# Winograd MLP section: storage for the token-side operand sums moved from the `t2` tag to the hidden-activation tag `hS`

A Trainium2 kernel in Tile, reviewed for correctness before it was run.

## The reference

~~~python
import math
import jax, jax.numpy as jnp
from jax import lax
import numpy as np
D_MODEL = 2048
BATCH = 1
SEQ = 256
DEPTH = 2
CHUNK = 64
Q_BLOCK = 128
N_MIXERS = 2
N_A = (DEPTH + 1) // 2
N_B = DEPTH // 2
SB_HEADS = 16
SB_HEAD_DIM = D_MODEL // SB_HEADS
SB_IN = 3 * SB_HEADS * SB_HEAD_DIM
DSA_HEADS = 16
DSA_KV_HEADS = 4
DSA_GROUP = DSA_HEADS // DSA_KV_HEADS
DSA_HEAD_DIM = D_MODEL // DSA_HEADS
IDX_HEADS = 16
IDX_HEAD_DIM = 64
IDX_TOPK_MAX = 256
DSA_SIZES = (DSA_HEADS * DSA_HEAD_DIM,
             DSA_KV_HEADS * DSA_HEAD_DIM,
             DSA_KV_HEADS * DSA_HEAD_DIM,
             IDX_HEADS * IDX_HEAD_DIM,
             IDX_HEAD_DIM,
             IDX_HEADS)
DSA_IN = sum(DSA_SIZES)
REL_BUCKETS = 32
REL_MAX_DIST = 128
D_FF = 4 * D_MODEL
RMS_EPS = 1e-6
kernel_name = "hybrid_stickbreak_dsa_streaming_trunk"
def rms_norm(x, g):
    xf = x.astype(jnp.float32)
    y = xf * lax.rsqrt(jnp.mean(xf * xf, axis=-1, keepdims=True) + RMS_EPS)
    return (y * g.astype(jnp.float32)).astype(x.dtype)
def t5_bucket(rel):
    half = REL_BUCKETS // 2
    max_exact = half // 2
    n = jnp.abs(rel)
    nf = jnp.maximum(n, max_exact).astype(jnp.float32)
    large = max_exact + (jnp.log(nf / max_exact) / math.log(REL_MAX_DIST / max_exact)
                         * (half - max_exact)).astype(jnp.int32)
    large = jnp.minimum(large, half - 1)
    return jnp.where(rel > 0, half, 0) + jnp.where(n < max_exact, n, large)
def stick_breaking_mixer(h, w_in, w_out):
    b, s, _ = h.shape
    q, k, v = jnp.split(h @ w_in, 3, axis=-1)
    q = q.reshape(b, s, SB_HEADS, SB_HEAD_DIM)
    k = k.reshape(b, s, SB_HEADS, SB_HEAD_DIM)
    v = v.reshape(b, s, SB_HEADS, SB_HEAD_DIM)
    scale = SB_HEAD_DIM ** -0.5
    outs = []
    for i in range(s // Q_BLOCK):
        q0 = i * Q_BLOCK
        q1 = q0 + Q_BLOCK
        z = jnp.einsum('bqhd,bkhd->bhqk', q[:, q0:q1], k[:, :q1],
                       preferred_element_type=jnp.float32) * scale
        t_pos = q0 + jnp.arange(Q_BLOCK)[:, None]
        s_pos = jnp.arange(q1)[None, :]
        causal = s_pos < t_pos
        log_1mb = jnp.where(causal, jax.nn.log_sigmoid(-z), 0.0)
        tail = lax.cumsum(log_1mb, axis=3, reverse=True) - log_1mb
        a = jnp.where(causal, jnp.exp(jax.nn.log_sigmoid(z) + tail), 0.0)
        outs.append(jnp.einsum('bhqk,bkhd->bqhd', a.astype(v.dtype), v[:, :q1]))
    o = jnp.concatenate(outs, axis=1).reshape(b, s, SB_HEADS * SB_HEAD_DIM)
    return o @ w_out
def dsa_mixer(h, w_in, w_out, q_gain, k_gain, rel_bias):
    b, s, _ = h.shape
    topk = min(IDX_TOPK_MAX, s // 4)
    splits = np.cumsum(DSA_SIZES)[:-1].tolist()
    q, k, v, qi, ki, wi = jnp.split(h @ w_in, splits, axis=-1)
    q = rms_norm(q.reshape(b, s, DSA_HEADS, DSA_HEAD_DIM), q_gain)
    k = rms_norm(k.reshape(b, s, DSA_KV_HEADS, DSA_HEAD_DIM), k_gain)
    v = v.reshape(b, s, DSA_KV_HEADS, DSA_HEAD_DIM)
    qi = qi.reshape(b, s, IDX_HEADS, IDX_HEAD_DIM)
    wi = wi.astype(jnp.float32) * IDX_HEADS ** -0.5
    idx_scale = IDX_HEAD_DIM ** -0.5
    att_scale = DSA_HEAD_DIM ** -0.5
    gather = jax.vmap(lambda arr, ind: arr[ind])
    outs = []
    for i in range(s // Q_BLOCK):
        q0 = i * Q_BLOCK
        q1 = q0 + Q_BLOCK
        t_pos = q0 + jnp.arange(Q_BLOCK)
        chunk_end = (t_pos // CHUNK + 1) * CHUNK
        admiss = jnp.arange(q1)[None, :] < chunk_end[:, None]
        dots = jnp.einsum('bqhd,bkd->bqhk', qi[:, q0:q1], ki[:, :q1],
                          preferred_element_type=jnp.float32) * idx_scale
        score = jnp.einsum('bqh,bqhk->bqk', wi[:, q0:q1], jax.nn.relu(dots))
        score = jnp.where(admiss[None], score, -jnp.inf)
        kb = min(topk, q1)
        _, sel = lax.top_k(score, kb)
        valid = sel < chunk_end[None, :, None]
        k_sel = gather(k[:, :q1], sel)
        v_sel = gather(v[:, :q1], sel)
        qg = q[:, q0:q1].reshape(b, Q_BLOCK, DSA_KV_HEADS, DSA_GROUP, DSA_HEAD_DIM)
        logits = jnp.einsum('bqngd,bqjnd->bqngj', qg, k_sel,
                            preferred_element_type=jnp.float32) * att_scale
        bias = rel_bias[:, t5_bucket(sel - t_pos[None, :, None])]
        bias = bias.reshape(DSA_KV_HEADS, DSA_GROUP, b, Q_BLOCK, kb).transpose(2, 3, 0, 1, 4)
        logits = jnp.where(valid[:, :, None, None, :], logits + bias.astype(jnp.float32), -jnp.inf)
        p = jax.nn.softmax(logits, axis=-1)
        o = jnp.einsum('bqngj,bqjnd->bqngd', p.astype(v.dtype), v_sel)
        outs.append(o.reshape(b, Q_BLOCK, DSA_HEADS * DSA_HEAD_DIM))
    o = jnp.concatenate(outs, axis=1)
    return o @ w_out
def setup_inputs(seed: int = 0) -> dict:
    key = jax.random.key(seed)
    ks = jax.random.split(key, 13)
    f32 = jnp.float32
    d_in = D_MODEL ** -0.5
    return {
        "x": jax.random.normal(ks[0], (BATCH, SEQ, D_MODEL), f32),
        "norm_mix": 1.0 + 0.02 * jax.random.normal(ks[1], (DEPTH, D_MODEL), f32),
        "w_in_a": jax.random.normal(ks[2], (N_A, D_MODEL, SB_IN), f32) * d_in,
        "w_out_a": jax.random.normal(ks[3], (N_A, SB_HEADS * SB_HEAD_DIM, D_MODEL), f32) * (SB_HEADS * SB_HEAD_DIM) ** -0.5,
        "w_in_b": jax.random.normal(ks[4], (N_B, D_MODEL, DSA_IN), f32) * d_in,
        "w_out_b": jax.random.normal(ks[5], (N_B, DSA_HEADS * DSA_HEAD_DIM, D_MODEL), f32) * (DSA_HEADS * DSA_HEAD_DIM) ** -0.5,
        "q_norm_b": 1.0 + 0.02 * jax.random.normal(ks[6], (N_B, DSA_HEAD_DIM), f32),
        "k_norm_b": 1.0 + 0.02 * jax.random.normal(ks[7], (N_B, DSA_HEAD_DIM), f32),
        "rel_bias": 0.5 * jax.random.normal(ks[8], (DSA_HEADS, REL_BUCKETS), f32),
        "norm_mlp": 1.0 + 0.02 * jax.random.normal(ks[9], (DEPTH, D_MODEL), f32),
        "w_up": jax.random.normal(ks[10], (DEPTH, D_MODEL, D_FF), f32) * d_in,
        "w_down": jax.random.normal(ks[11], (DEPTH, D_FF, D_MODEL), f32) * D_FF ** -0.5,
    }
def reference(x, norm_mix, w_in_a, w_out_a, w_in_b, w_out_b, q_norm_b, k_norm_b,
              rel_bias, norm_mlp, w_up, w_down):
    for i in range(DEPTH):
        h = rms_norm(x, norm_mix[i])
        j = i // N_MIXERS
        if i % N_MIXERS == 0:
            x = x + stick_breaking_mixer(h, w_in_a[j], w_out_a[j])
        else:
            x = x + dsa_mixer(h, w_in_b[j], w_out_b[j], q_norm_b[j], k_norm_b[j], rel_bias)
        h = rms_norm(x, norm_mlp[i])
        x = x + jnp.square(jax.nn.relu(h @ w_up[i])) @ w_down[i]
    return x
_drawn_inputs = setup_inputs
def setup_inputs(seed=0):
    import zlib
    import numpy as np
    out = dict(_drawn_inputs(seed))
    spreads = {}
    factors = {'q_norm_b': 8.0, 'k_norm_b': 8.0}
    for name, (base, spread) in spreads.items():
        noise = np.random.default_rng([zlib.crc32(name.encode()), seed]).standard_normal(out[name].shape)
        drawn = base * np.exp(spread * noise) if base else spread * noise
        out[name] = __import__('jax').numpy.asarray(drawn.astype(out[name].dtype))
    for name, factor in factors.items():
        out[name] = (out[name] * factor).astype(out[name].dtype)
    return out
~~~

## The kernel before

This version deadlocked:

~~~text
DeadlockException: Deadlock detected!
Tile t2_3607 (needed by I-3608, InstTensorTensor from kernel.py::251) is waiting for a slot of tag 't2' (without tag= or offset=, a tile's tag is its name) of pool 'section128' (bufs=4); all of that tag's slots are held by t2_3526, t2_3528, t2_3531, t2_3553.
Tile wraw_3796 (needed by I-3797, InstDMACopy from kernel.py::770) is waiting for a slot of tag 'wraw' (without tag= or offset=, a tile's tag is its name) of pool 'wpool' (bufs=5); all of that tag's slots are held by wraw_3428, wraw_3581, wraw_3690, wraw_3711, wraw_3767.
Tile sraw_3834 (needed by I-3835, InstDMACopy from kernel.py::770) is waiting for a slot of tag 'sraw' (without tag= or offset=, a tile's tag is its name) of pool 'section128' (bufs=4); all of that tag's slots are held by sraw_3462, sraw_3627, sraw_3722, sraw_3724.
Tile w_3831 (needed by I-3832, InstActivation from kernel.py::77) is waiting for a slot of tag 'w' (without tag= or offset=, a tile's tag is its name) of pool 'wpool' (bufs=3); all of that tag's slots are held by w_3751, w_3804, w_3815.
If the tiles on a line above must be live at the same time, raise bufs= for their tag or give some of them another tag.
  line 847, in kernel: with tile.TileContext(nc, schedule_with_timeline_sim=True) as tc:
~~~

Parts that the change does not touch are left out, as marked.

~~~python
from contextlib import ExitStack
import concourse.bass as bass
import concourse.tile as tile
from concourse import mybir
from concourse.masks import make_identity
from concourse._compat import with_exitstack
F32 = mybir.dt.float32
F32R = mybir.dt.float32r
BF16 = mybir.dt.bfloat16
AF = mybir.ActivationFunctionType
OP = mybir.AluOpType
AX = mybir.AxisListType
PSUM = bass.MemoryType.PSUM
P = 128
D = 2048
S = 256
KT = D // P
HEADS = 16
KV = 4
GRP = HEADS // KV
IDX_D = 64
FF = 4 * D
CHUNK = 64
TOPK = 64
EPS = 1e-6
SCALE = P ** -0.5
NEG = -1e38
TAKEN = -3e38
OFF = -1e30
BUCKET_FROM = list(range(8)) + [8, 12, 16, 23, 32, 46, 64, 91]
REL = 383
STEPS = ((3, 5, 9, 11), (3, 5, 9, 11))
WT = 1024
KB = WT // 512
KA = WT // 256
QB = KT // KB
QA = KT // KA
RAW = 5
LEAD = 2
PINNED = 16
HK = KT // 2
LASTF = 7
SPAN = (9, 2, 5)
EARLY = 5
RAWS = {"wraw": RAW, "sraw": 4}
BANK = 128
SHIFT = 8
class Raw:
    def __init__(self, src, a, b, tag="wraw"):
        self.src, self.a, self.b, self.tag, self.last, self.ap = src, a, b, tag, None, None
class Item:
    def __init__(self, raws, a, b, mm, moving=False, source=None):
        self.raws, self.a, self.b, self.mm, self.moving, self.post = raws, a, b, mm, moving, []
        self.source = source or (lambda: raws[0].ap)
def plain(src, a, b, mm, moving=False):
    return Item([Raw(src, a, b)], a, b, mm, moving)
@with_exitstack
def trunk(ctx, tc, x, norm_mix, w_in_a, w_out_a, w_in_b, w_out_b, q_norm_b, k_norm_b, rel_bias,
          norm_mlp, w_up, w_down, out):
    nc = tc.nc
    x, out = x[0], out[0]
    w_in_a, w_out_a, w_in_b, w_out_b = w_in_a[0], w_out_a[0], w_in_b[0], w_out_b[0]
    consts = ctx.enter_context(tc.tile_pool(name="consts", bufs=1))
    wpool = ctx.enter_context(tc.tile_pool(name="wpool", bufs=3))
    tmp = ctx.enter_context(tc.tile_pool(name="tmp", bufs=2))
    accp = ctx.enter_context(tc.tile_pool(name="accp", bufs=3, space=PSUM))
    auxp = ctx.enter_context(tc.tile_pool(name="auxp", bufs=2, space=PSUM))
    drp = ctx.enter_context(tc.tile_pool(name="drp", bufs=1, space=bass.MemoryType.DRAM))
    opening = tc.tile_pool(name="opening", bufs=1, reuse_waits="tile")
    early = opening.__enter__()
    act, dve, pool, pe = nc.scalar, nc.vector, nc.gpsimd, nc.tensor
    pinned = [True]
    def pin(ins):
        if pinned[0]:
            tc.keep_in_program_order(ins)
    def copy(o, i, scale=1.0):
        pin(act.activation(o, i, AF.Copy, scale=scale))
    consts.tile([P, 96], F32, name="pad")
    tmp.tile([P, 24], F32, name="pad", bufs=1)
    graw = early.tile([98, P], F32, name="graw")
    nc.scalar.dma_start(graw[0:32, :], norm_mix.rearrange("l (k p) -> (l k) p", p=P))
    act.preload_act_table_set("natural_log_exp_and_others")
    ident = consts.tile([P, P], F32, name="ident")
    make_identity(nc, ident)
    onesf = early.tile([P, P], F32, name="onesf")
    pool.memset(onesf, 1.0)
    tri = early.tile([P, P], F32R, name="tri")
    trif = early.tile([P, P], F32, name="trif")
    pool.affine_select(out=trif, in_=onesf, pattern=[[-1, P]], compare_op=OP.is_ge, fill=0.0,
                       base=0, channel_multiplier=1)
    dve.tensor_copy(tri, trif)
    ones = early.tile([P, P], F32R, name="ones")
    dve.tensor_copy(ones, onesf)
    xs = consts.tile([P, 2, D], F32, name="xs")
    xT = consts.tile([P, KT, 2, S], F32R, name="xT")
    ss = consts.tile([P, 2, 4], F32, name="ss")
    rs = consts.tile([P, 2], F32, name="rs")
    gains = consts.tile([P, 98], F32, name="gains")
    wide = {}
    def load_x(lo, hi):
        pin(nc.sync.dma_start(xs[:, :, lo:hi], x[:, lo:hi].rearrange("(t p) d -> p t d", p=P)))
    def turn_gains(lo, hi):
        ps = auxp.tile([P, 512], F32, name="aux")
        pin(pe.transpose(ps[:, lo:hi], graw[lo:hi, :], ident[lo:hi, lo:hi]))
        pin(dve.tensor_copy(gains[:, lo:hi], ps[:, lo:hi]))
    def more_gains():
        pin(nc.sync.dma_start(graw[64:96, :], norm_mlp.rearrange("l (k p) -> (l k) p", p=P)))
        pin(nc.sync.dma_start(graw[96:97, :], q_norm_b))
        pin(nc.sync.dma_start(graw[97:98, :], k_norm_b))
    def prep(c, col, squares=True, halves=(0, 1)):
        block = [xs[:, t, c * 512:(c + 1) * 512] for t in range(2)]
        if col >= 64:
            for t in range(2):
                even = tmp.tile([P, 2, S], F32, name="jc").rearrange("p a b -> p (a b)")
                copy(even, block[t], scale=rs[:, t:t + 1])
                block[t] = even
        for h in halves:
            ps = auxp.tile([P, 2, S], F32, name="aux")
            for j in range(2):
                kt = 4 * c + 2 * h + j
                ks = slice((2 * h + j) * P, (2 * h + j + 1) * P)
                for t in range(2):
                    pin(pe.transpose(ps[:, j, t * P:(t + 1) * P], block[t][:, ks], ident))
            for j in range(2):
                kt = 4 * c + 2 * h + j
                g = gains[:, col + kt:col + kt + 1]
                copy(xT[:, kt, 0, :], ps[:, j, :], scale=g)
                pin(dve.scalar_tensor_tensor(xT[:, kt, 1, :], ps[:, j, :], g,
                                             xT[:, kt, 0, :].bitcast(F32), op0=OP.mult,
                                             op1=OP.subtract))
        if squares:
            for t in range(2):
                square(c, t)
    def square(c, t):
        junk = tmp.tile([P, 512], BF16, name="junk", bufs=1)
        pin(act.activation(junk, xs[:, t, c * 512:(c + 1) * 512], AF.Square,
                           accum_out=ss[:, t, c:c + 1]))
    def rsqrt(o, m, n):
        y = tmp.tile([P, 8], F32, name="rs_y")
        z = tmp.tile([P, 8], F32, name="rs_z")
        act.activation(y[:, :n], m, AF.Ln)
        act.activation(y[:, :n], y[:, :n], AF.Exp, scale=-0.5)
        dve.tensor_mul(z[:, :n], y[:, :n], y[:, :n])
        dve.tensor_mul(z[:, :n], z[:, :n], m)
        dve.tensor_scalar(z[:, :n], z[:, :n], -0.5, 1.5, op0=OP.mult, op1=OP.add)
        dve.tensor_mul(o, y[:, :n], z[:, :n])
    def row_scale():
        m = tmp.tile([P, 2], F32, name="rs_m")
        dve.tensor_reduce(m, ss, axis=AX.X, op=OP.add)
        dve.tensor_scalar(m, m, 1.0 / D, EPS, op0=OP.mult, op1=OP.add)
        rsqrt(rs, m, 2)
    def row_scale_wide():
        ps = auxp.tile([P, 512], F32, name="aux")
        for t in range(2):
            pe.transpose(ps[:, t * P:(t + 1) * P], rs[:, t:t + 1].to_broadcast([P, P]), ident)
        dve.tensor_copy(wide["RS"], ps[:, :S])
    accs = {}
    def rows(w, r0, nr, c0, ncol):
        return w[r0:r0 + nr, c0:c0 + ncol].rearrange("(a p) c -> p a c", p=P)
    def tokens_out(items, key, w, r0, c0, lhs, q, done, n=KT, apart=False):
        def mm(wh, wl):
            if q == 0 and apart:
                accs[key] = [auxp.tile([P, 512], F32, name="aux") for _ in range(2)]
            elif q == 0:
                acc = accp.tile([P, 2, 512], F32, name="acc")
                accs[key] = [acc[:, t, :] for t in range(2)]
            acc = accs[key]
            for t in range(2):
                for j in range(KB):
                    k = KB * q + j
                    ts = slice(t * P, (t + 1) * P)
                    pin(pe.matmul(acc[t], lhs(k, 0, ts), wh[:, j, :], start=(k == 0), stop=False))
                    pin(pe.matmul(acc[t], lhs(k, 0, ts), wl[:, j, :], start=False, stop=False))
                    pin(pe.matmul(acc[t], lhs(k, 1, ts), wh[:, j, :], start=False,
                                  stop=(k == n - 1)))
        it = plain(rows(w, r0 + KB * P * q, KB * P, c0, 512), KB, 512, mm, True)
        if q == n // KB - 1:
            it.post.append(lambda: done(accs.pop(key)))
        items.append(it)
    def of(x):
        return lambda k, part, ts: x()[:, k, part, ts]
    def feats_out(items, key, w, c0, q, done):
        def mm(wh, wl):
            if q == 0:
                accs[key] = accp.tile([P, 2, 512], F32, name="acc")
            acc = accs[key]
            for j in range(KA):
                k = KA * q + j
                for m in range(2):
                    ms = slice(m * P, (m + 1) * P)
                    pe.matmul(acc[:, m, :], wh[:, j, ms], xT[:, k, :, :], start=(k == 0), stop=False)
                    pe.matmul(acc[:, m, 0:S], wl[:, j, ms], xT[:, k, 0, :], start=False,
                              stop=(k == KT - 1))
        it = plain(rows(w, KA * P * q, KA * P, c0, 256), KA, 256, mm)
        if q == QA - 1:
            it.post.append(lambda: done(accs.pop(key)))
        items.append(it)
    def joined(acc):
        c = tmp.tile([P, 2, S], F32, name="jc")
        u = tmp.tile([P, 2, S], F32, name="ju")
        copy(c, acc[:, :, S:])
        dve.tensor_add(u, acc[:, :, :S], c)
        return u
    def add_residual(c, next_col, acc, scale=None):
        for t in range(2):
            xc = xs[:, t, c * 512:(c + 1) * 512]
            if scale is None:
                dve.tensor_add(xc, acc[t], xc)
            else:
                dve.scalar_tensor_tensor(xc, acc[t], scale[:, t:t + 1], xc,
                                         op0=OP.mult, op1=OP.add)
        if next_col is not None:
            prep(c, next_col)
    def side_by_side(n, parts, m=2, late=0):
        return ([(g, q) for q in range(parts - late) for g in range(m)]
                + [(g, q) for g in range(m) for q in range(parts - late, parts)]
                + [(g, q) for g in range(m, n) for q in range(parts)])
    def out_proj(items, w, L, next_col, m):
        for g, q in side_by_side(4, QB, m, 2):
            tokens_out(items, ("wo", g), w, 0, 512 * g, of(L), q,
                       lambda acc, g=g: add_residual(g, next_col, acc))
    def mlp(l, next_col):
        sec = {}
        def begin(pl):
            sec["pool"] = pl
            sec["xS"] = pl.tile([P, 4, HK, 2, P], F32R, name="xS", bufs=1)
        def stats():
            back = tmp.tile([P, 2], F32, name="back")
            dve.reciprocal(back, rs)
            row_scale()
            sec["rs2"] = tmp.tile([P, 2], F32, name="rs2")
            dve.tensor_mul(sec["rs2"], rs, back)
            dve.tensor_mul(sec["rs2"], sec["rs2"], sec["rs2"])
        def temp(name="t2", bufs=4):
            return sec["pool"].tile([P, WT], F32, name=name, bufs=bufs)
        def whole(b, half):
            t = sec["a", half] = temp().rearrange("p (k t) -> p k t", k=4)
            ks = slice(HK * half + 4 * b, HK * half + 4 * b + 4)
            dve.tensor_add(t, xT[:, ks, 0, :].bitcast(F32), xT[:, ks, 1, :].bitcast(F32))
        def mixed(b, n):
            a11, a21 = sec["a", 0][:, :, :P], sec["a", 0][:, :, P:]
            a12, a22 = sec["a", 1][:, :, :P], sec["a", 1][:, :, P:]
            if n % 2 == 0:
                sec["d", n // 2] = temp().rearrange("p (n k t) -> p n k t", n=2, k=4)
            d = lambda m: sec["d", m // 2][:, m % 2]
            if n == 0:
                dve.tensor_sub(d(0), a21, a22)
            elif n == 1:
                dve.tensor_sub(d(1), d(0), a11)
            elif n == 2:
                dve.tensor_sub(d(2), a11, a21)
            else:
                dve.tensor_add(d(3), a12, d(1))
        def parted(b, m):
            d, x = sec["d", m], sec["xS"][:, 2 * m:2 * m + 2, 4 * b:4 * b + 4]
            for n in range(2):
                copy(x[:, n, :, 0, :], d[:, n])
            for n in range(2):
                dve.tensor_sub(x[:, n, :, 1, :], d[:, n], x[:, n, :, 0, :].bitcast(F32))
        def forms():
            out = []
            for b in range(2):
                out += [lambda b=b: whole(b, 0), lambda b=b: whole(b, 1)]
                out += [lambda b=b, n=n: mixed(b, n) for n in range(4)]
                out += [lambda b=b: parted(b, 0), lambda b=b: parted(b, 1)]
            return out
        def square_up(c):
            act.activation(c, c, AF.Relu)
            act.activation(c, c, AF.Square)
        def up_done(h, s, acc):
            u = joined(acc)
            square_up(u)
            hi = h()[:, 2 * s:2 * s + 2, 0, :]
            copy(hi, u)
            dve.tensor_sub(h()[:, 2 * s:2 * s + 2, 1, :], u, hi.bitcast(F32))
        def h_tile(f):
            if f not in sec:
                sec[f] = sec["pool"].tile([P, HK, 2, S], F32R, name="hS", bufs=2)
            return sec[f]
        def up():
            its = []
            for s, q in side_by_side(4, QA):
                feats_out(its, ("up", s), w_up[l], 256 * s, q,
                          lambda acc, s=s: up_done(lambda: h_tile(0), s, acc))
            return its
        def seven(f, c0):
            g, w = {}, w_up[l]
            quarter = lambda k, t: lambda kt, part: xT[:, HK * k + kt, part, t * P:(t + 1) * P]
            summed = lambda n: lambda kt, part: sec["xS"][:, n, kt, part, :]
            def block(k, n, s, tag):
                return Raw(rows(w, 1024 * k + 256 * s, 256, c0 + 512 * n, 512), KB, 512, tag)
            def item(raws, bank, x, s, source, opens=True):
                def mm(wh, wl):
                    acc = bank()
                    on = dict(skip_group_check=not opens)
                    for j in range(KB):
                        k = KB * s + j
                        pe.matmul(acc, x(k, 0), wh[:, j, :], start=opens and k == 0, stop=False, **on)
                        pe.matmul(acc, x(k, 0), wl[:, j, :], start=False, stop=False, **on)
                        pe.matmul(acc, x(k, 1), wh[:, j, :], start=False, stop=k == HK - 1, **on)
                return Item(raws, KB, 512, mm, True, source)
            def pair(n):
                def bank():
                    if "pair" not in g:
                        g["pair"] = accp.tile([P, 2, 512], F32, name="acc")
                    return g["pair"][:, n, :]
                return bank
            def single(name):
                def bank():
                    if name not in g:
                        g[name] = auxp.tile([P, 512], F32, name="aux")
                    return g[name]
                return bank
            first, second = [], []
            for s in range(HK // KB):
                b11, b12 = block(0, 0, s, "wraw"), block(0, 1, s, "sraw")
                b21, b22 = block(1, 0, s, "sraw"), block(1, 1, s, "sraw")
                def sums(s=s, b11=b11, b12=b12, b22=b22):
                    t = g["t", s] = temp().rearrange("p (a b) -> p a b", a=KB)
                    dve.tensor_add(b11.ap, b11.ap, b12.ap)
                    pool.dma_start(b12.ap, b22.src, accum_op=OP.add)
                    dve.tensor_add(t, b11.ap, b22.ap)
                    return b22.ap
                def last_sum(s=s, b21=b21):
                    dve.tensor_add(b21.ap, g["t", s], b21.ap)
                    return b21.ap
                first += [item([b11], pair(0), quarter(0, 0), s, lambda b=b11: b.ap),
                          item([b12, b22], single("v"), summed(3), s, sums),
                          item([], single("z"), summed(0), s, lambda b=b11: b.ap),
                          item([], pair(1), summed(2), s, lambda b=b12: b.ap)]
                first[-2].uses = [b11]
                first[-1].uses = [b12]
                second += [item([b21], single("y"), quarter(1, 0), s, lambda b=b21: b.ap),
                           item([], pair(0), summed(1), s, lambda s=s: g["t", s], False),
                           item([], pair(1), quarter(1, 1), s, last_sum, False)]
                second[-1].uses = [b21]
            def se(n):
                if "se" not in g:
                    g["se"] = sec["pool"].tile([P, 3, 512], F32, name="se", bufs=1)
                return g["se"][:, n, :]
            def flat(name):
                return tmp.tile([P, 2, S], F32, name=name).rearrange("p a b -> p (a b)")
            def between():
                copy(se(0), pair(0)())
                g["s5"] = flat("jc")
                copy(g["s5"], g["z"])
            def between2():
                dve.tensor_sub(se(1), g["s5"], pair(1)())
                dve.tensor_add(se(2), g["s5"], g["v"])
            def after():
                g["s2"] = flat("jc")
                copy(g["s2"], pair(0)())
                dve.tensor_add(se(0), g["y"], se(0))
                dve.tensor_sub(se(2), se(2), pair(0)())
            def after2():
                dve.tensor_sub(se(1), se(1), pair(0)())
                dve.tensor_add(g["s2"], pair(1)(), g["s2"])
            def turn(n, c0, c1):
                h, kts = h_tile(f), slice(4 * n, 4 * n + 4)
                acc = accp.tile([P, 2, 512], F32, name="acc")
                ps = acc.rearrange("p a (k t) -> p (a k) t", k=2)
                for k in range(4):
                    for t, c in enumerate((c0, c1)):
                        pe.transpose(ps[:, k, t * P:(t + 1) * P], c[:, k * P:(k + 1) * P], ident)
                hi = h[:, kts, 0, :]
                copy(hi, ps)
                dve.tensor_sub(h[:, kts, 1, :], ps, hi.bitcast(F32))
            ends = [after, after2,
                    lambda: (square_up(se(2)), square_up(se(1))),
                    lambda: (square_up(se(0)), square_up(g["s2"])),
                    None, lambda: turn(1, se(2), se(1)), None, lambda: turn(0, se(0), g["s2"])]
            return first, second, [between, between2], ends
        def down(f):
            its = []
            for g in range(4):
                for q in range(HK // KB):
                    tokens_out(its, ("dn", g), w_down[l], 1024 * f, 512 * g,
                               lambda k, part, ts: sec[f][:, k, part, ts], q,
                               lambda acc, g=g: down_done(f, g, acc), HK,
                               apart=next_col is None and (f, g) == (LASTF, 3))
            return its
        def down_done(f, g, acc):
            if f < LASTF or next_col is not None:
                add_residual(g, next_col if f == LASTF else None, acc, sec["rs2"])
                return
            for t in range(2):
                for i in range(2):
                    half = slice(256 * i, 256 * i + 256)
                    cs = slice(512 * g + 256 * i, 512 * g + 256 * i + 256)
                    dve.scalar_tensor_tensor(xs[:, t, cs], acc[t][:, half], sec["rs2"][:, t:t + 1],
                                             xs[:, t, cs], op0=OP.mult, op1=OP.add)
                    (nc.sync, nc.scalar)[i].dma_start(out[t * P:(t + 1) * P, cs], xs[:, t, cs])
        def spread(many, few):
            out, n = [], 0
            for i, it in enumerate(many):
                out.append(it)
                while n < len(few) and (n + 1) * len(many) <= (i + 1) * len(few):
                    out.append(few[n])
                    n += 1
            return out + few[n:]
        def put(items, at, fs, step=1):
            for n, f in enumerate(fs):
                items[at + n * step].post.append(f)
        ds = up()
        ds[2 * QA + 1].post.append(stats)
        todo = forms()
        put(ds, 5, [lambda n=n: (todo[2 * n](), todo[2 * n + 1]()) for n in range(8)])
        for f in range(LASTF + 1):
            ds += down(f)
        items, late = ds[:16 - EARLY], []
        ds = ds[16 - EARLY:]
        n1, n2, n3 = SPAN
        for f in range(1, LASTF + 1):
            first, second, mid, ends = seven(f, 1024 * f)
            items += spread(first, ds[:n1])
            for n, e in late:
                items[n].post.append(e)
            at = len(items) - 1
            items += ds[n1:n1 + n2] + spread(second, ds[n1 + n2:n1 + n2 + n3])
            put(items, at, mid)
            at = len(items) - 1
            late = [(at + n, e) for n, e in enumerate(ends) if e]
            ds = ds[n1 + n2 + n3:]
        items += ds
        for n, e in late:
            items[n].post.append(e)
        return items, begin
    def mixer_a():
        items = []
        st = {}
        def begin(pl):
            st["pool"] = pl
            st["vs"] = pl.tile([P, 2, D], F32, name="vs", bufs=1)
            st["oT"] = pl.tile([P, HEADS, 2, S], F32R, name="oT", bufs=1)
            st["RSq"] = pl.tile([P, S], F32, name="RSq", bufs=1)
            wide["RS"] = pl.tile([P, S], F32, name="RS", bufs=1)
        def mk(shape, name, dt=F32, bufs=2):
            return st["pool"].tile(shape, dt, name=name, bufs=bufs)
        def v_done(g, acc):
            for t in range(2):
                copy(st["vs"][:, t, g * 512:(g + 1) * 512], acc[t], scale=rs[:, t:t + 1])
        def qk_done(which, hp, acc):
            u = joined(acc)
            r = mk([P, 2, S], which + "T")
# ... lines 445 to 447 left out
        def z_step(hp):
            q, k = st.pop(("q", hp)), st.pop(("k", hp))
            acc = accp.tile([P, 2, 512], F32, name="acc")
# ... lines 451 to 454 left out
            copy(z, acc.rearrange("p a b -> p (a b)")[:, :768])
            e = mk([P, 768], "e", bufs=1)
            dve.scalar_tensor_tensor(e, z, -1.0, z, op0=OP.mult, op1=OP.min)
            act.activation(e, e, AF.Exp)
# ... lines 459 to 466 left out
        def causal(e):
            for v in (e[:, 0:512].rearrange("p (h t) -> p h t", h=2)[:, :, 0:P],
                      e[:, 512:768].rearrange("p (h t) -> p h t", h=2)):
                pool.affine_select(out=v, in_=v, pattern=[[0, 2], [1, P]], compare_op=OP.is_gt,
                                   fill=0.0, base=0, channel_multiplier=-1)
        def tail_step(hp):
            z, sph, spl = st.pop(("sp", hp))
            acc = accp.tile([P, 2, 512], F32, name="acc")
# ... lines 475 to 487 left out
        def o_step(hp):
            a, vs, oT = st.pop(("a", hp)), st["vs"], st["oT"]
            ps = auxp.tile([P, 2, S], F32, name="aux")
# ... lines 491 to 524 left out
    bv_d = drp.tile([HEADS, P, REL], F32, name="bv_d")
    bias = {}
    def bias_rows(pl):
        rb = tmp.tile([P, 32], F32, name="rb", bufs=1)
        tc.keep_in_program_order(nc.scalar.dma_start(
            rb, rel_bias.unsqueeze(1).to_broadcast([HEADS, P // HEADS, 32])))
        bv = pl.tile([P, REL + 1], F32, name="bv", bufs=1)[:, :REL]
        for k, (lo, hi) in enumerate(zip(BUCKET_FROM, BUCKET_FROM[1:] + [256])):
            pool.tensor_copy(bv[:, 256 - hi:256 - lo], rb[:, k:k + 1].to_broadcast([P, hi - lo]))
            lo, hi = max(lo, 1), min(hi, 128)
            if lo < hi:
                pool.tensor_copy(bv[:, 255 + lo:255 + hi],
                                 rb[:, 16 + k:17 + k].to_broadcast([P, hi - lo]))
        bias["rows"] = bv
# ... lines 539 to 542 left out
    def mixer_b():
        items = []
        st = {}
        def mk(shape, name, dt=F32, bufs=1):
            return st["pool"].tile(shape, dt, name=name, bufs=bufs)
        def begin(pl):
            st["pool"] = pl
            st["oT"] = mk([P, HEADS, 2, S], "oT", F32R)
            st["qiT"] = mk([P, 8, S], "w8")
            st["kiT"] = mk([P, S], "kiT")
            wide["RS"] = mk([P, S], "RS")
            st["wi"] = tmp.tile([P, 2, HEADS], F32, name="wi", bufs=1)
# ... lines 555 to 559 left out
        TOKS = (slice(0, P), slice(P, 384))
# ... lines 561 to 563 left out
        def qi_done(m, acc):
            c = tmp.tile([P, 2, S], F32, name="jc")
            copy(c, acc[:, :, S:])
            dve.tensor_add(st["qiT"][:, 2 * m:2 * m + 2, :], acc[:, :, :S], c)
        def ki_part(q):
            def mm(wh, wl):
                if q == 0:
                    accs["ki"] = accp.tile([P, 2, 512], F32, name="acc")
# ... lines 572 to 578 left out
        def ki_done():
            acc = accs.pop("ki")
            c = tmp.tile([P, 2, S], F32, name="jc")[:, 0, :]
            u = tmp.tile([P, 2, S], F32, name="ju")[:, 0, :]
# ... lines 583 to 588 left out
        def wi_step():
            u = st.pop("u")
            ps = auxp.tile([P, 512], F32, name="aux")
            for t in range(2):
                pe.transpose(ps[:, t * P:t * P + 80], u[:80, t * P:(t + 1) * P], ident[:80, :80])
            r32 = tmp.tile([P, 2], F32, name="r32")
# ... lines 595 to 598 left out
        def score_step(m):
            kiT, sc = st["kiT"], st["sc"]
            halves = [slice(0, 64), slice(64, P)]
            ps = accp.tile([P, 2, 512], F32, name="acc")
# ... lines 603 to 621 left out
        def top_step():
            for cs in TOKS:
                m8 = tmp.tile([P, 8], F32, name="m8")
# ... lines 625 to 629 left out
        def bias_load(n):
            b = st["bias", n] = mk([P, GRP, 384], "bias", bufs=2)
            for cs, w, base in ((TOKS[0], P, 255), (TOKS[1], S, 127)):
                src = bass.AP(tensor=bv_d.tensor, offset=bv_d.offset + GRP * n * P * REL + base,
# ... lines 634 to 639 left out
        def normed(acc, key):
# ... lines 641 to 644 left out
            sq = tmp.tile([P, 8], F32, name="nsq")
            for t in range(2):
                for h in range(GRP):
                    junk = tmp.tile([P, 512], BF16, name="junk", bufs=1)
# ... lines 649 to 651 left out
            y = tmp.tile([P, 8], F32, name="nry")
# ... lines 653 to 656 left out
        def turned(key, dst, gain):
            r = st.pop(key)
            for t in range(2):
                ps = auxp.tile([P, GRP, P], F32, name="aux")
# ... lines 661 to 671 left out
        def logits_step(n):
            qT, kT, b = st.pop("qT"), st["kT"], st.pop(("bias", n))
            l = st["p", n] = mk([P, GRP, 384], "w8")
            mx = tmp.tile([P, 2, GRP], F32, name="mx")
            sm = tmp.tile([P, 2, GRP], F32, name="sm")
            for t, lo, hi in ((0, 0, GRP), (1, 0, GRP // 2), (1, GRP // 2, GRP)):
                cs, w, hs = TOKS[t], P * (t + 1), slice(lo, hi)
                ps = auxp.tile([P, hi - lo, w], F32, name="aux")
# ... lines 680 to 690 left out
        def turn_step(n):
            l = st.pop(("p", n))
            ph, pl = st["pT", n] = mk([P, 3, 512], "ph", F32R), mk([P, 3, 512], "pl", F32R)
            for c in range(3):
                ps = auxp.tile([P, GRP, P], F32, name="aux")
# ... lines 696 to 700 left out
        def o_step(n):
# ... lines 702 to 704 left out
            for t, parts in ((0, ((0, 0),)), (1, ((0, 1), (1, 2)))):
                ps = auxp.tile([P, GRP, P], F32, name="aux")
# ... lines 707 to 749 left out
    sections = [mixer_a(), mlp(0, 16), mixer_b(), mlp(1, None)]
    items = [it for sec in sections for it in sec[0]]
    first = {}
    n = 0
# ... lines 754 to 765 left out
    def load(raw):
        home = wpool if raw.tag == "wraw" else now[0]
        raw.ap = home.tile([P, WT], F32, name=raw.tag, bufs=RAWS[raw.tag])[:, :raw.a * raw.b].rearrange(
            "p (a b) -> p a b", a=raw.a)
        pin(nc.sync.dma_start(raw.ap, raw.src))
    def loads(done, most=None):
        n, full = 0, set()
        for raw in list(queue):
# ... lines 774 to 776 left out
            if len(before) >= RAWS[raw.tag] and before[-RAWS[raw.tag]].last > done:
                full.add(raw.tag)
            if raw.tag not in full:
                queue.remove(raw)
                before.append(raw)
                load(raw)
                n += 1
    def split(i):
        if i < len(items):
            it = items[i]
            pair = wpool.tile([P, 2 * WT + BANK], F32R, name="w")
            at = SHIFT if it.moving else 0
            wh, wl = (pair[:, at + h * WT:at + h * WT + it.a * it.b].rearrange(
                "p (a b) -> p a b", a=it.a) for h in range(2))
            raw = it.source()
# ... lines 792 to 812 left out
    for i, it in enumerate(items):
        if i in first:
            if section is not None:
                section.__exit__(None, None, None)
                if opening is not None:
                    opening.__exit__(None, None, None)
                    opening = None
            section = tc.tile_pool(name=f"section{i}", bufs=1, reuse_waits="tile")
# ... lines 821 to 829 left out
_INS = ["x", "norm_mix", "w_in_a", "w_out_a", "w_in_b", "w_out_b", "q_norm_b", "k_norm_b", "rel_bias",
        "norm_mlp", "w_up", "w_down"]
_OUTS = [((1, 256, 2048), "float32")]
def kernel(**inputs):
# ... lines 834 to 838 left out
    for name in _INS:
        a = np.ascontiguousarray(inputs[name])
        arrays[f"in_{name}_dram"] = a
        args.append(nc.dram_tensor(f"in_{name}_dram", a.shape, mybir.dt.from_np(a.dtype),
                                   kind="ExternalInput").ap())
    for i, (shape, dtype) in enumerate(_OUTS):
        args.append(nc.dram_tensor(f"out_{i}_dram", shape, mybir.dt.from_np(np.dtype(dtype)),
# ... lines 846 to 851 left out
~~~

## The change

The fused MLP forms its token-side Winograd sums in scratch blocks before splitting them into `xS`. Those blocks shared the four `t2` slots with the weight sums of `seven`, and that tag ran out of slots. The change places the four blocks in one 16 KiB tile of tag `hS`, whose second slot is idle until the second hidden block is turned. `t2` is then left to the four weight sums of each round, with no extra SBUF.

~~~diff
--- before.py
+++ after.py
@@ -232,17 +232,21 @@
             dve.tensor_mul(sec["rs2"], rs, back)
             dve.tensor_mul(sec["rs2"], sec["rs2"], sec["rs2"])
         def temp(name="t2", bufs=4):
             return sec["pool"].tile([P, WT], F32, name=name, bufs=bufs)
+        def draft(n):
+            if "draft" not in sec:
+                sec["draft"] = sec["pool"].tile([P, 4, WT], F32, name="hS", bufs=2)
+            return sec["draft"][:, n, :]
         def whole(b, half):
-            t = sec["a", half] = temp().rearrange("p (k t) -> p k t", k=4)
+            t = sec["a", half] = draft(half).rearrange("p (k t) -> p k t", k=4)
             ks = slice(HK * half + 4 * b, HK * half + 4 * b + 4)
             dve.tensor_add(t, xT[:, ks, 0, :].bitcast(F32), xT[:, ks, 1, :].bitcast(F32))
         def mixed(b, n):
             a11, a21 = sec["a", 0][:, :, :P], sec["a", 0][:, :, P:]
             a12, a22 = sec["a", 1][:, :, :P], sec["a", 1][:, :, P:]
             if n % 2 == 0:
-                sec["d", n // 2] = temp().rearrange("p (n k t) -> p n k t", n=2, k=4)
+                sec["d", n // 2] = draft(2 + n // 2).rearrange("p (n k t) -> p n k t", n=2, k=4)
             d = lambda m: sec["d", m // 2][:, m % 2]
             if n == 0:
                 dve.tensor_sub(d(0), a21, a22)
             elif n == 1:
~~~

## The check

The check is the build for the chip, then a run in the instruction-level simulator with its race detector on. The run must end, and the outputs must be finite and agree with the reference within bounds. The ways it can end:

A. it passes
B. a data race: two accesses to the same memory (SBUF, PSUM or DRAM) that nothing orders, a PSUM bank conflict among them
C. a semaphore race: a wait that different increments can meet, or an increment or clear that is not ordered with a wait and can change what the wait sees
D. deadlock or hang: instructions wait on each other for ever, whether the build finds the cycle, the simulator stops, or the run times out
E. NaN or inf turns up in an output or on the way
F. wrong values: finite, but they differ from the reference by more than the check allows
G. a read of memory that was never written or still holds another tile's data, or an access out of bounds
H. the build refuses the kernel: no space, an operand or instruction that the hardware rules do not allow, or a check of the builder such as low-precision accumulation
I. the chip stops the program with an error

## The review, before the run

**The old deadlock.** By tile number, `t2` held the two `whole` tiles of b=1 (3526, 3528), the first weight sum (3531) and the first `mixed` tile (3553). Line 251 then needed a fifth. The number gaps fit a trip that runs `split(i+2)`, loads, `mm(i)`, then the posts of item i. For example, 16 matmuls fit exactly between 3531 and 3553.

After the change only `g["t", s]` uses `t2`: `HK // KB` = 4 per round. Each is last read in `second`, before the next round's `sums`. Closed.

**`hS` slots.** `draft` is [P, 4, 1024] F32, 16 KiB. `h_tile` is [P, 8, 2, 256], also 16 KiB, so space is unchanged.
- `draft` is first written in the post of up item 5, and `h_tile(0)` in the post of item 6.
- `draft` is last read by `parted(1, ·)` at `ds[12]`. `h_tile(1)` first appears in `turn` after round 1.
- From there h1, h3, h5, h7 reuse the draft's slot and h2, h4, h6 reuse h0's. Each predecessor's `down` has ended in time. Safe.

**Reuse inside `draft`.** `whole(1, ·)` overwrites what `mixed(0, ·)` read, and `mixed(1, ·)` overwrites what `parted(0, ·)` read. It is one tile, so Tile orders these. Every byte read was written earlier. The views divide as 4×256 and 2×4×128. Safe.

**`xS`.** `parted(1, ·)` runs after `first[3]`, and its blocks are first read at `first[9]`. Safe.

**Algebra.** The sums give C11 = se(0), C12 = se(2), C22 = se(1), C21 = s2. Signs check.

**Other slots, in program order.** `w` needs 3 with `LEAD` = 2. `accp` peaks at 3 and `auxp` at 2. `jc` holds s5 and then s2. No new cycle found. The two accumulating `pair` halves are separate banks.

**Least trusted: the tail after round 7.** `turn` must fill `h_tile(7)` before `down(7)` reads it.
- `up` gives 16 items and `down` gives 8 × 16, so `ds` has 144. `ds[:16 - EARLY]` takes 11 and seven rounds take `SPAN` = 16 each, which leaves 21.
- Those 21 are the last five items of `down(6)`, at at+1 to at+5, and then `down(7)`, starting at at+6.
- In `ends`, `turn(1, se(2), se(1))` is entry 5 and `turn(0, se(0), g["s2"])` is entry 7. They run in the posts of at+5 and at+7.
- `turn(1)` writes `slice(4 * n, 4 * n + 4)` = k 4..7. k 0..3 come only from `turn(0)`.
- `down(7)`'s first item, at at+6, computes `k = KB * q + j` with q=0. It reads `sec[7][:, 0..1]` one item before `turn(0)` is issued. The item at at+7 reads k 2..3 in its `mm`, still ahead of its own post.

No KeyError arises, because `turn(1)` has already created the tile. Tile has no earlier write of those bytes to wait for. It can only make `turn(0)` wait for the matmuls, which is the wrong direction. The slot's previous tenant is h5, so the four k blocks still hold h5's values under an earlier tile's ownership. The simulator refuses such a read.

Earlier rounds are safe: with `first(f+1)` interleaved, `down(f)[0]` lands near at+17. The fault is in untouched code and sits behind the build deadlock. Swapping the two `turn` entries would fit: k 0..3 by at+5, k 4..7 by at+7, with `down(7)[2]` at at+8. Setting `EARLY` = 7 would also clear it.

**Unseen.** The main loop's middle and parts of the mixers are left out. The tile numbers support `mm` before post, and `done(accs.pop(key))` requires it.

Chances: A 8%, B 2%, C 1%, D 5%, E 2%, F 5%, G 74%, H 2%, I 1%.

Forecast: G

## The result

The version read memory that it had not written, or went out of bounds.

~~~text
RuntimeError: Attempt to read data for sbuf tensor hS_8096 (id: 1038) accessed memory that's potentially conflicting with
  - hS_6810 (line 282, id: 873)
~~~

## The repair

A later version passed the same check. Against the failing version:

~~~diff
--- before.py
+++ after.py
@@ -369,23 +369,24 @@
                 hi = h[:, kts, 0, :]
                 copy(hi, ps)
                 dve.tensor_sub(h[:, kts, 1, :], ps, hi.bitcast(F32))
             ends = [after, after2,
                     lambda: (square_up(se(2)), square_up(se(1))),
                     lambda: (square_up(se(0)), square_up(g["s2"])),
                     None, lambda: turn(1, se(2), se(1)), None, lambda: turn(0, se(0), g["s2"])]
             return first, second, [between, between2], ends
         def down(f):
-            its = []
+            its, n = [], HK // KB
             for g in range(4):
-                for q in range(HK // KB):
-                    tokens_out(its, ("dn", g), w_down[l], 1024 * f, 512 * g,
-                               lambda k, part, ts: sec[f][:, k, part, ts], q,
+                for q in range(n):
+                    at = (q + n // 2) % n
+                    tokens_out(its, ("dn", g), w_down[l], 1024 * f + KB * P * (at - q), 512 * g,
+                               lambda k, part, ts, d=KB * (at - q): sec[f][:, k + d, part, ts], q,
                                lambda acc, g=g: down_done(f, g, acc), HK,
                                apart=next_col is None and (f, g) == (LASTF, 3))
             return its
         def down_done(f, g, acc):
             if f < LASTF or next_col is not None:
                 add_residual(g, next_col if f == LASTF else None, acc, sec["rs2"])
                 return
             for t in range(2):
                 for i in range(2):
@@ -418,18 +419,20 @@
             first, second, mid, ends = seven(f, 1024 * f)
             items += spread(first, ds[:n1])
             for n, e in late:
                 items[n].post.append(e)
             at = len(items) - 1
             items += ds[n1:n1 + n2] + spread(second, ds[n1 + n2:n1 + n2 + n3])
             put(items, at, mid)
             at = len(items) - 1
             late = [(at + n, e) for n, e in enumerate(ends) if e]
+            if f == LASTF:
+                late = [(at + max(n - 1, 0), e) for n, e in enumerate(e for e in ends if e)]
             ds = ds[n1 + n2 + n3:]
         items += ds
         for n, e in late:
             items[n].post.append(e)
         return items, begin
     def mixer_a():
         items = []
         st = {}
         def begin(pl):
~~~

## Which parts matter

Each of these was run through the same check:

- only the part of the repair at lines 378 to 382 (from `its = []`) of the failing version: passed the check
- only the part of the repair at lines 427 to 427 (from `ds = ds[n1 + n2 + n3:]`) of the failing version: passed the check

## Why

The fault is in how the last round's `ends` are placed against the items left over after it. It sits outside the edited lines.

**Arithmetic.** `up()` gives 4 × `QA` = 16 items. Each `down(f)` gives 4 × (`HK // KB`) = 16, so `ds` starts with 16 + 8 × 16 = 144.
- `ds[:16 - EARLY]` takes 11, and seven rounds take 9 + 2 + 5 = 16 each, which is 112.
- That leaves 21 items: the last five of `down(6)`, then all 16 of `down(7)`.
- After round 7, `late = [(at + n, e) for n, e in enumerate(ends) if e]` puts `turn(1, se(2), se(1))` in the post of item at+5. It puts `turn(0, se(0), g["s2"])` in the post of at+7.
- `items += ds` puts the five `down(6)` items at at+1 to at+5. `down(7)`'s first item falls at at+6.

**Order of events.**
1. Post of at+5: `turn(1, ...)` calls `h_tile(7)` and writes `kts` = 4..7 only.
2. Item at+6 has q = 0 and reads `sec[f][:, k, part, ts]` for k = 0, 1. Nothing has written them.
3. Item at+7 reads k = 2, 3.
4. Its post then issues `turn(0, ...)`, which writes k = 0..3.

Tile sees the reads first, so it can only hold `turn(0, ...)` behind them. The two `hS` slots alternate, so the bytes of k = 0..3 still belong to the block two rounds earlier, h5.

The message matches. Line 282 is the `tile(...)` call in `h_tile`, so the conflicting owner `hS_6810` is a hidden block. It is not the new `draft`, which is created at line 238. The change only removed the deadlock that had stopped the build earlier.

Earlier rounds escape. There `down(f)[0]` is the sixth down item in `spread(first, ds[:n1])`, behind 11 items of `first`. That is at+17, well after at+7.

**The repair.** It has two parts. Each passed the check alone, so either is enough and neither depends on the other.
- **Lines 378 to 382.** With n = 4, `at = (q + n // 2) % n` visits k blocks in the order 4–5, 6–7, 0–1, 2–3. The weight rows shift by `KB * P * (at - q)` and the left operand by `d=KB * (at - q)`, so the pairing is kept. `start` and `stop` still follow q. Items at+6 and at+7 now read what `turn(1, ...)` wrote. Item at+8 is the first to read k = 0, after `turn(0, ...)`.
- **The lines inserted before line 427.** For `LASTF` the six real ends are packed at offsets 0, 0, 1, 2, 3, 4. Both turns are then issued by the post of at+4, before `down(7)` starts at at+6.

Both are cures: every block is written, in code order, before the matmul that reads it. No line of the repair is unrelated. The first part also changes the summation order of the other `down` blocks, which the fault did not require.

**Not settled.** The message does not say which of the two `mlp` sections or which k block failed. Both sections build the same order, so the one that runs first would be expected to fail first. The main loop's trip is partly left out. The conclusion needs only that items run in list order, since at+6's matmuls precede at+7's post either way.

## On a chip

Yes, going by the code: the first two items of `down(7)` would multiply old bytes, most likely h5's, against the weight rows of k = 0..3. That would put finite but wrong values into the first 512 columns of the residual, with nothing in the code to raise an error. No chip run is shown.

## The review in hindsight

The forecast, G, was right and for the right reason. The step that decided it was the count of leftover items: "which leaves 21", split into five of `down(6)` and then `down(7)` "starting at at+6". This was set against the posts "at+5 and at+7".

A second good step was to ask which k blocks each `turn` writes, instead of stopping at the tile's existence. `turn(1)` creates the tile, so a check at tile level would have seen a writer ahead of the reader.

The review also named h5 as the previous tenant of the slot. The tool's line 282 agrees that the owner is an `h_tile` block and not the draft. It closed the edited lines first and then went on into code the diff leaves alone, where the fault was.

Its two suggested cures, swapping the turn entries or `EARLY` = 7, were not run. The swap mirrors the first part of the repair: it changes the order of writing, where the repair changes the order of reading. No real flaw bears on the result.

## What to carry to other kernels

When work is attached to items by offset, recount the last round by itself: the filler that separates producer from consumer in the steady rounds may be missing there. Check writer before reader for each sub-block of a tile, since a partial write creates the tile and hides the missing part. When a change removes a build failure, review the untouched code behind it as well, because that code may never have reached the simulator.
